# A change to a kernel

A Trainium2 kernel in raw Bass. Each change is traced through the code before it is run; then its result is given, and at the end why.

## The inputs

From the reference program:

~~~python
D_MODEL = 1024
BATCH = 1
SEQ = 256
DEPTH = 1
N_META = 16
D_MIX = 2 * D_MODEL
EPS = 1e-6
HG_WIDTH = D_MIX // 2
HG_DK = 128
HG_HEADS = HG_WIDTH // 128
HG_DV = HG_WIDTH // HG_HEADS
HG_KEY = HG_HEADS * HG_DK
HG_CHUNK = 16
M2_WIDTH = D_MIX - HG_WIDTH
M2_HEADDIM = 64
M2_HEADS = M2_WIDTH // M2_HEADDIM
M2_STATE = 128
M2_GROUPS = 2
M2_HPG = M2_HEADS // M2_GROUPS
M2_GN = M2_GROUPS * M2_STATE
M2_XBC = M2_WIDTH + 2 * M2_GN
M2_CONV = 4
M2_CHUNK = 64
DT_MIN = 1e-3
DT_MAX = 1e-1
D_FF = 2816
FFN_CONV = 3
PROJ_SIZES = (HG_KEY, HG_KEY, HG_WIDTH, HG_WIDTH, M2_WIDTH, M2_XBC, M2_HEADS)
D_PROJ = sum(PROJ_SIZES)
PROJ_SPLITS = tuple(int(v) for v in np.cumsum(PROJ_SIZES)[:-1])
GRID_W = 64
CTX_LEN = 256
CONV_WIDTH = D_MODEL // 2
RET_HEADS = 4
RET_HEAD_DIM = (D_MODEL - CONV_WIDTH) // RET_HEADS
RET_WIDTH = RET_HEADS * RET_HEAD_DIM
MIX_WIDTH = CONV_WIDTH + RET_WIDTH
RET_CHUNK = 128
ROPE_BASE = 10000.0
N_EXPERTS = 16
EC_CAPACITY_FACTOR = 2
RMS_EPS = 1e-6
def setup_inputs(seed=0):
    out = dict(first_inputs(seed))
    for name, value in second_inputs(seed + 1).items():
        if name != "x":
            out[name + "_2"] = value
    return out
def setup_inputs(seed=0):
    import zlib
    import numpy as np
    out = dict(_drawn_inputs(seed))
    spreads = {}
    factors = {'hg_lb_logits': 4.429,
     'post_ffn_g_2': 4.024,
     'conv_b_2': 3.062,
     'ret_norm_g_2': 3.85,
     'b_router_2': 4.817}
    for name, (base, spread) in spreads.items():
        noise = np.random.default_rng([zlib.crc32(name.encode()), seed]).standard_normal(out[name].shape)
        drawn = base * np.exp(spread * noise) if base else spread * noise
        out[name] = jnp.asarray(drawn.astype(out[name].dtype))
    for name, factor in factors.items():
        out[name] = (out[name] * factor).astype(out[name].dtype)
    return out
~~~

## The kernel

This version passes the check below. Parts that the changes do not touch are left out, as marked.

~~~python
from contextlib import ExitStack
import numpy as np
import concourse.bass as bass
from concourse import mybir
F32 = mybir.dt.float32
F32R = mybir.dt.float32r
U32 = mybir.dt.uint32
ACT = mybir.ActivationFunctionType
ALU = mybir.AluOpType
AX = mybir.AxisListType.X
P = 128
D = 1024
KT = D // P
META, SEQ = 16, 256
T = META + SEQ
WINDOWS = [(0, 128), (128, 128), (256, 16)]
LEVELS = [16, 32, 64, 128]
HEADS = 8
# ... lines 19 to 21 left out
L = 256
RH = 4
NE, CAP, DE = 16, 32, 2048
RING = 6
RING1 = 5
HB = 4
UNIT = 4096
# ... lines 29 to 31 left out
NPROJ = 52
# ... lines 33 to 77 left out
    put("slot", np.tile(np.arange(1, CAP + 1, dtype=np.float32)[None], (P, 1)))
# ... lines 79 to 86 left out
class Steps:
    def __init__(self, engine, sem):
        self.engine, self.sem, self.n, self.turn = engine, sem, 0, 0
# ... lines 90 to 94 left out
    def link(self, ins):
        self(ins)
        self.wait()
# ... lines 98 to 100 left out
    def close(self, turns, steps):
# ... lines 102 to 108 stand in the diff
        sems = {}
        def ev(name):
            if name not in sems:
                sems[name] = ctx.enter_context(nc.semaphore("s_" + name))
            return sems[name]
# ... lines 114 to 116 left out
        ring = sb("ring", [P, RING, UNIT])
        arena = sb("arena", [P, WORDS])
        uT = sb("uT", [P, KT, T])
# ... lines 120 to 125 left out
        hT = sb("hT", [P, KT, T])
        par = sb("par", [P, 4 * P])
        mod = sb("mod", [P, 48, 2])
        cond = sb("cond", [P, KT, 32])
        ones = sb("ones", [P, P])
        ones4 = sb("ones4", [P, P])
        ones1 = sb("ones1", [P, P])
        eps = sb("eps", [P, 1])
        bc = sb("bc", [P, 2, 2 * L])
        small = sb("small", [P, 256])
# ... lines 136 to 138 left out
        ps = ctx.enter_context(nc.psum_tensor("ps", [P, 8, 512], F32))
# ... lines 140 to 155 left out
        ident = cs("ident")
        def pc(name, i=0, n=1):
            b, at, rows = PAR[name]
            return par[:, b * P + at + i:b * P + at + i + n]
# ... lines 160 to 175 left out
        uhi = A.take(KT, T)
# ... lines 177 to 218 left out
        mixed = A.take(KT, L)
        mx = A.take(KT, L)
# ... lines 221 to 231 left out
        Gt = A.take(L)
        xs = A.take(KT, CAP)
        sa = A.take(512)
        he = A.take(512)
# ... lines 236 to 241 stand in the diff
            return ring[:, u % RING1, :]
# ... lines 243 to 246 left out
        def kview(w):
            return w.rearrange("(k p) c -> p k c", p=P)
# ... lines 249 to 260 left out
        u_up = []
# ... lines 262 to 270 left out
        U0 = len(units)
        slot_count = [0] * RING
        ready_at = []
# ... lines 274 to 276 left out
        def slot_ready(u):
            return ev(f"slot{u % RING1}_loaded")
# ... lines 279 to 286 left out
        for half in range(2):
# ... lines 288 to 314 left out
        def _(sp):
# ... lines 316 to 335 left out
            def more_parameters():
# ... lines 337 to 350 left out
                for half in range(2):
                    load(bcast8[64 * half:64 * half + 64, 0:8],
                         a["m2_d"].rearrange("o (k two) -> o two k", two=2)[:, half, :].to_broadcast([64, 8]), "small_loaded",
                         allow_slow_non_contiguous=True)
                load(bcast8[:, 8:24], a["b_router_2"].to_broadcast([P, 16]), "small_loaded")
# ... lines 356 to 363 stand in the diff
                if u == u_up[6]:
                    sp.wait_ge(ev("out_done"), 1)
                    load(ctok[:], a["ctx_2"][0].rearrange("(w p) c -> p w c", p=P), "ctx_loaded")
# ... lines 367 to 402 stand in the diff
            def open_tile(name):
# ... lines 404 to 408 left out
            def done(mm):
                mm.then_inc(ev("tiles_done"), 1)
            def weights(u):
                pe.wait_ge(slot_ready(u), ready_at[u])
            def used(u_count=1):
                pe.wait_ge(ev("tiles_done"), opened[0])
                pe.nop().then_inc(ev("units_used"), u_count)
            def group(pairs, o):
                for i, (l, r) in enumerate(pairs):
                    mm = pe.matmul(o, l, r, start=i == 0, stop=i == len(pairs) - 1)
                return mm
            def split_products(name, o, xhi, xlo, k0=0, first=True, last=True, x_ready=None, ks=None):
                c = CH[name]
                pe.wait_ge(ev("w_lo"), c + 1)
                hi, lo = r_(rounded(c)), r_(chunks[c][1])
                nk = hi.shape[1]
                for k in ks or range(nk):
                    if x_ready is not None:
                        pe.wait_ge(ev("u_tiles"), x_ready + k + 1)
                    pe.matmul(o, hi[:, k, :], r_(xhi(k0 + k)), start=first and k == 0, stop=False)
                    mm = pe.matmul(o, hi[:, k, :], r_(xlo(k0 + k)), start=False, stop=False)
                    if k == nk - 1:
                        mm.then_inc(ev("hi_used"), 1)
                    mm = pe.matmul(o, lo[:, k, :], r_(xhi(k0 + k)), start=False, stop=last and k == nk - 1)
                return mm
# ... lines 434 to 448 left out
            def turn_parameters(blocks):
                for b in blocks:
                    n = PAR_ROWS[b]
                    mm = pe.transpose(ps[:, 3 if b == 0 else 4, b * P:b * P + n], prow[0:n, b, :], ident[0:n, 0:n])
                mm.then_inc(ev("par_turned"), 1)
# ... lines 454 to 461 stand in the diff
                    pe.wait_ge(ev("mod_done"), n)
# ... lines 463 to 526 left out
            def hg_turn(h):
# ... lines 528 to 539 left out
                for l in range(4):
                    q = hg_B[:, b, max(l - 1, 0), :]
                    for w in range(2):
                        s = slice(w * P, w * P + P)
# ... lines 544 to 555 stand in the diff
                pe.matmul(ps[:, 6, 256:T], hg_v[0:16, 2, :], hg_P2[0:16, :], start=True, stop=False)
                pe.matmul(ps[:, 6, 256:T], hg_S[:, 1, :], hg_B[:, b, 3, 256:T], start=False, stop=True).then_inc(ev("hg_out"), 1)
            def hg_mean(h):
                pe.wait_ge(ev("hg_squared"), h + 1)
                pe.matmul(ps[:, 7, 0:T], ones1[:], hg_sq, start=True, stop=True).then_inc(ev("hg_mean"), 1)
# ... lines 561 to 567 stand in the diff
                    pe.wait_ge(ev("small_loaded"), 16 * 8)
# ... lines 569 to 585 left out
                    norm_sum("mz0", T, lambda k: proj[:, TX + k, :], ones4, 4)
# ... lines 587 to 599 stand in the diff
            for k in range(3):
                split_products(f"ob{k}", early[k][:, 0:T], lambda i: proj[:, TX + i, :], lambda i: proj[:, TZ + i, :], last=False, ks=range(4))
# ... lines 602 to 606 left out
            for half in range(2):
                for k in range(KT):
# ... lines 609 to 614 stand in the diff
                        pe.wait_ge(ev("m2_normed"), 2)
                    late = half == 0 and k < 3
                    o = early[k] if late else open_tile(f"o{'ba'[half]}{k}")
                    thi, tlo = ((TX, TZ), (TF_, TQ))[half]
                    done(split_products(f"o{'ba'[half]}{k}", o[:, 0:T], lambda i: proj[:, thi + i, :], lambda i: proj[:, tlo + i, :],
                                        first=not late, ks=range(4, KT) if late else None))
                    if m == 3:
                        pe.wait_ge(ev("tiles_done"), TN[f"o{'ba'[half]}{k}"] + 1)
                        pe.nop().then_inc(ev("units_used"), 1)
# ... lines 624 to 631 stand in the diff
                    done(split_products(f"f{2 * i + s}", o[:, 0:T], lambda k: uhi2[:, k, :], lambda k: uT[:, k, :],
                                        x_ready=None if i or s else KT))
# ... lines 634 to 649 left out
            for k in range(KT):
# ... lines 651 to 657 left out
                done(mm)
# ... lines 659 to 666 stand in the diff
# ... lines 667 to 679 left out
            def rotate(j):
# ... lines 681 to 683 left out
                src, n = (pq[:, j, :], L) if j < RH else (pk[:, j - RH, :], 2 * L)
# ... lines 685 to 706 left out
            def ret_mean(h, which):
# ... lines 708 to 710 left out
                src = ry[:, h, :] if which == 0 else rr[:, 1, 0:L]
                pe.matmul(ps[:, 3, 0:L], ones1[:], src, start=True, stop=True).then_inc(ev("ret_mean"), 1)
            for r in range(28):
# ... lines 714 to 722 left out
                if r in (17, 20, 23, 26):
# ... lines 724 to 731 stand in the diff
# ... lines 732 to 757 left out
# ... lines 758 to 763 stand in the diff
            for b in range(4):
                pe.matmul(ps[:, 4 + b, :], ident, zeros, start=True, stop=False, skip_group_check=True)
            pe.wait_ge(ev("router_steps"), 2 + 1)
# ... lines 767 to 775 stand in the diff
                    group([(h2tok[:, w, k * P:k * P + P], sel[:, w, e, :]) for w in range(2)], ps[:, 3, k * CAP:k * CAP + CAP])
# ... lines 777 to 796 left out
                for i in range(4):
                    s = (8 + i) % RING
                    pe.wait_ge(ev(f"slot{s}_loaded"), e * 32 + (slot_count[s] + 16 * (1 + (8 + i) // RING)))
                    w = ring[:, s, :].rearrange("p (j c) -> p j c", j=4)
                    for half in range(2):
                        for j in range(4):
                            mm = pe.matmul(ps[32 * j:32 * j + 32, half, :], heT[:, i, 32 * j:32 * j + 32], w[:, j, 512 * half:512 * half + 512],
# ... lines 804 to 823 stand in the diff
            def evict(name, dst, n, fn, rows=P, **kw):
                act.wait_ge(ev("tiles_done"), TN[name] + 1)
                act.activation(dst, bank_of(name)[0:rows, 0:n], fn, **kw).then_inc(ev("tiles_freed"), 1)
# ... lines 827 to 871 left out
            act.activation(small[:, 0:16], small[:, 0:16], ACT.Exp).then_inc(ev("lb_exp"), 1)
            root("n1", T)
# ... lines 874 to 881 stand in the diff
# ... lines 882 to 912 left out
            def hg_keys(h):
                act.wait_ge(ev("hg_turned"), h + 1)
                act.activation(hg_ke, ps[:, 7, 0:256].rearrange("p (w c) -> p w c", w=2), ACT.Copy).then_inc(ev("hg_ke"), 1)
            def hgrn(j):
                h = (j - 32) // 3
                if (j - 32) % 3 == 0 and 1 <= h <= HEADS:
                    act.wait_ge(ev("hg_head"), h)
                    act.activation(r_(proj[:, TF_ + h - 1, :]), proj[:, TQ + h - 1, :], ACT.Copy).then_inc(ev("hg_hi"), 1)
# ... lines 921 to 929 stand in the diff
                    act.wait_ge(ev("hg_out"), h + 1)
                    act.activation(hg_sq, ps[:, 6, 0:T], ACT.Square).then_inc(ev("hg_squared"), 1)
                if (j - 32) % 3 == 2:
                    act.wait_ge(ev("hg_mean"), h + 1)
                    act.activation(hg_lf, ps[:, 7, 0:T], ACT.Sqrt, bias=eps[:]).then_inc(ev("hg_root"), 1)
# ... lines 935 to 941 left out
            for j in range(NPROJ):
# ... lines 943 to 963 left out
                fn = {0: ACT.Silu, 1: ACT.Sigmoid, 2: ACT.Copy, 3: ACT.Silu, 4: ACT.Silu}.get(unit_ // 2, ACT.Copy)
# ... lines 965 to 972 stand in the diff
            act.wait_ge(ev("mz1_done"), 1)
            act.activation(bc[:, 0, 0:T], ps[:, 3, 0:T], ACT.Sqrt, bias=eps[:]).then_inc(ev("root"), 1)
# ... lines 975 to 982 left out
            for k in range(KT):
                act.wait_ge(ev("stream_tiles"), 2 * KT + k + 1)
                act.activation(uT[:, k, :], hT[:, k, :], ACT.Square).then_inc(ev("squares"), 1)
            root("n2", T)
# ... lines 987 to 994 stand in the diff
            for i in range(FT):
                for s in range(2):
# ... lines 997 to 1001 left out
                    act.activation(fc[:, i % 2, s, :], bank_of(f"f{2 * i + s}")[:, 0:T], ACT.Identity, scale=pc("ffw2", m),
                                   bias=pc("ffb", m)).then_inc(ev("ffn_tap"), 1)
# ... lines 1004 to 1020 left out
            for k in range(KT):
# ... lines 1022 to 1024 left out
                act.activation(uT[:, k, :], hT[:, k, :], ACT.Square).then_inc(ev("squares"), 1)
# ... lines 1026 to 1033 stand in the diff
            root("n4", L)
            for k in range(KT):
                act.wait_ge(ev("mod_scaled"), k + 1)
                act.activation(hx[:, k, 0:L], hx[:, k, 0:L], ACT.Identity, bias=mod[:, k, 0:1]).then_inc(ev("mod_tiles"), 1)
# ... lines 1038 to 1053 left out
            for r in range(28):
                n, m = divmod(r, 4)
                width = 2 * L if n in (1, 2) else L
                dst = (pq, pk, pv, pcg, pu, pg, pb)[n][:, m, :]
# ... lines 1058 to 1064 left out
                if r in (17, 20, 23, 26):
# ... lines 1066 to 1073 stand in the diff
            root("n5", L)
            for k in range(KT):
                act.wait_ge(ev("x_tiles"), KT + k + 1)
                act.activation(uT[:, k, 0:L], hT[:, k, 0:L], ACT.Square).then_inc(ev("squares"), 1)
            root("n6", L)
            for k in range(KT):
                act.wait_ge(ev("mod_scaled"), KT + k + 1)
                act.activation(h2[:, k, :], h2[:, k, :], ACT.Identity, bias=mod[:, 24 + k, 0:1]).then_inc(ev("mod_tiles"), 1)
            act.wait_ge(ev("router_steps"), 1)
            act.activation(aff[:], aff[:], ACT.Exp).then_inc(ev("soft_exp"), 1)
# ... lines 1084 to 1091 stand in the diff
                act.wait_ge(ev("hidden_turned"), e + 1)
# ... lines 1093 to 1112 stand in the diff
        def _(dve):
            st = Steps(dve, ev("dve_steps"))
            tt, ts, stt = dve.tensor_tensor, dve.tensor_scalar, dve.scalar_tensor_tensor
# ... lines 1116 to 1144 left out
            def normed(name, turn, hi):
                inverse_root(T)
                for k in range(KT + 1):
                    if k < KT:
                        stt(uT[:, k, :], hT[:, k, :], pc(name, k), bc[:, 1, 0:T], ALU.mult, ALU.mult).then_inc(ev("u_full"), 1)
                    if k:
# ... lines 1151 to 1159 stand in the diff
            def mod_add(n):
                dve.wait_ge(ev("mod_turned"), n + 1)
                tt(mod[:, 4 * n:4 * n + 4, :], ps[:, 3, 0:8].rearrange("p (b c) -> p b c", c=2),
                   pc("bada", 4 * n, 4).unsqueeze(2).to_broadcast([P, 4, 2]), ALU.add).then_inc(ev("mod_done"), 1)
# ... lines 1164 to 1332 left out
            def hgrn(j):
                h = (j - 32) // 3
                if (j - 32) % 3 == 0 and 1 <= h <= HEADS:
                    dve.wait_ge(ev("hg_hi"), h)
                    tt(r_(proj[:, TQ + h - 1, :]), proj[:, TQ + h - 1, :], f_(proj[:, TF_ + h - 1, :]), ALU.subtract).then_inc(ev("hg_lo"), 1)
                if j < 32 or h >= HEADS:
                    return
                if (j - 32) % 3 == 0:
                    hg_values(h)
                    hg_mask(h)
                    if h + 1 < HEADS:
                        hg_cumulate(h + 1)
                if (j - 32) % 3 == 1:
                    hg_states(h)
                    if h + 1 < HEADS:
                        hg_decay(h + 1)
                if (j - 32) % 3 == 2:
                    hg_finish(h)
            for j in range(NPROJ):
# ... lines 1352 to 1375 left out
                if j == 30:
                    dve.wait_ge(ev("m2_out"), 8)
                    st(dve.memset(hg_P, 0.0))
# ... lines 1379 to 1393 stand in the diff
            hgrn(52)
            def add_tile(name, k, n=T):
# ... lines 1396 to 1398 left out
                tt(hT[:, k, 0:n], hT[:, k, 0:n], bank_of(name)[:, 0:n], ALU.add).then_inc(ev("tiles_freed"), 1)
                dve.wait_ge(ev("tiles_freed"), TN[name] + 1)
                dve.nop().then_inc(ev("stream_tiles"), 1)
            for k in range(KT):
                if 1 <= k <= 5:
                    hgrn(52 + k)
                add_tile(f"ob{k}", k)
# ... lines 1406 to 1413 stand in the diff
# ... lines 1414 to 1455 left out
            for k in range(KT):
# ... lines 1457 to 1465 stand in the diff
                stt(hx[:, k, 0:L], hT[:, k, 0:L], gain[:, k, 0:1], bc[:, 1, 0:L], ALU.mult, ALU.mult).then_inc(ev("mod_scaled"), 1)
# ... lines 1467 to 1469 left out
            def rotate(j):
                src, n = (pq[:, j, :], L) if j < RH else (pk[:, j - RH, :], 2 * L)
# ... lines 1472 to 1521 left out
            for r in range(28):
# ... lines 1523 to 1542 left out
                if r == 24:
                    for h in range(3):
# ... lines 1545 to 1552 stand in the diff
                    dve.wait_ge(ev("tiles_freed"), TN["w0"])
# ... lines 1554 to 1566 stand in the diff
            inverse_root(L)
            dve.wait_ge(ev("x_tiles"), KT + KT)
            for k in range(KT):
                stt(h2[:, k, :], hT[:, k, 0:L], small[:, 144 + k:145 + k], bc[:, 1, 0:L], ALU.mult, ALU.mult).then_inc(ev("mod_scaled"), 1)
# ... lines 1571 to 1597 left out
            for w in range(2):
                st(tt(selg[:, w], sel[:, w], aff[:, w, :].unsqueeze(2).to_broadcast([P, NE, CAP]), ALU.mult))
# ... lines 1600 to 1607 stand in the diff
                for w in range(2):
                    st(dve.tensor_copy(sg4[:, w], selg[:, w, e, :].unsqueeze(1).to_broadcast([P, 4, CAP])))
# ... lines 1610 to 1619 left out
                dve.wait_ge(ev("units_used"), e * 12 + (U0 + 12))
                dve.tensor_copy(ye[:, 512:1024], ps[:, 1, :]).then_inc(ev("y_other"), 1)
                dve.wait_ge(ev("y_other"), e + 1)
                dve.wait_ge(ev("y_half"), e + 1)
# ... lines 1624 to 1642 stand in the diff
         "post_ffn_g_2", "w_in_2", "conv_w_2", "conv_b_2", "ret_decay_logit_2", "ret_norm_g_2", "w_out_2",
         "w_router_2", "b_router_2", "w_gate_2", "w_up_2", "w_down_2"]
# ... lines 1645 to 1655 left out
~~~

## The check

Each version is built for the chip and then run in the instruction-level simulator with its race detector on. The run must end, and the outputs must be finite and agree with the reference within bounds. A version can fail by a data race, a semaphore race, a deadlock, NaN or inf, wrong values, a read of memory that it has not written, or a refusal by the build. The simulator fills memory that was never written with NaN and refuses most reads of bytes that still belong to an earlier tile.

## Change 1, to the kernel above

~~~diff
--- before.py
+++ after.py
@@ -102,7 +102,7 @@
         assert self.n - self.start == steps, (self.n - self.start, steps)
         self.turn = 0
         self.n += (turns - 1) * steps
-def build(nc, a, out, stop=99):
+def build(nc, a, out):
     with ExitStack() as ctx:
         def sb(name, shape, dt=F32):
             return ctx.enter_context(nc.sbuf_tensor(name, shape, dt))
@@ -236,6 +236,8 @@
         heT = A.take(4, P)
         ye = A.take(D)
         assert A.at <= hx_at
+        gtok = mixed.rearrange("p k l -> p (k l)")[:, 0:D]
+        ysq = mixed.rearrange("p k l -> p (k l)")[:, D:2 * D]
         A = Arena(hx_at + 2 * KT * L)
         otok = A.take(2, D)
         def slot(u):
@@ -356,8 +358,7 @@
                 load(bcast8[:, 24:32], a["ret_decay_logit_2"].rearrange("o d h -> o (d h)").to_broadcast([P, 8]), "small_loaded")
                 load(wsm[:, 0], kview(w_in)[:, :, 6656:6672], "small_loaded")
                 load(wsm[:, 1], kview(a["w_router_2"][0]), "small_loaded")
-            last = {1: 0, 2: 25, 4: 25, 5: 29, 6: 46}.get(stop, U0)
-            for u in range(last):
+            for u in range(U0):
                 stream(u)
                 if u == 1:
                     more_parameters()
@@ -367,36 +368,30 @@
                 if u == u_dn[1][1]:
                     sp.wait_ge(ev("units_used"), u_up[-1] + 1)
                     load(dist[:].rearrange("p a b -> p (a b)"), a["dist"], "dist_loaded")
-            if stop < 9:
-                for u in range(max(0, last - RING), last):
-                    sp.wait_ge(slot_ready(u), ready_at[u])
-                if last > u_up[6]:
-                    sp.wait_ge(ev("ctx_loaded"), 16)
-            if stop >= 9:
-                def expert_unit(used, e, i, after=0):
-                    s = i % RING
-                    if i < 8:
-                        w = a["w_gate_2" if i < 4 else "w_up_2"][0, after:][e]
-                        src = kview(w)[:, 2 * (i % 4):2 * (i % 4) + 2, :]
-                        dst = ring[:, s, :].rearrange("p (k c) -> p k c", k=2)
-                    else:
-                        w = a["w_down_2"][0].rearrange("e f c -> (e f) c")[bass.ds(e * DE, DE), :]
-                        src = w.rearrange("(j b p) c -> b p j c", b=4, p=P)[i - 8]
-                        dst = ring[:, s, :].rearrange("p (j c) -> p j c", j=4)
-                    sp.wait_ge(ev("units_used"), used)
-                    sp.dma_start(dst, src).then_inc(ev(f"slot{s}_loaded"), 16)
-                for i in range(RING):
-                    before = [u for u in range(U0) if u % RING1 == i]
-                    expert_unit(before[-1] + 1 if before else U0 - RING1, 0, i)
-                with sp.Fori(0, NE - 1) as e:
-                    for i in range(RING, 12 + RING):
-                        expert_unit(e * 12 + (U0 + i - RING + 1), e, i % 12, i // 12)
-                for i in range(RING, 12):
-                    expert_unit((NE - 1) * 12 + (U0 + i - RING + 1), NE - 1, i)
-                for w in range(2):
-                    sp.wait_ge(ev("out_ready"), w + 1)
-                    sp.dma_start(out[0, w * P:w * P + P, :], otok[:, w, :]).then_inc(ev("stored"), 16)
-                sp.wait_ge(ev("stored"), 32)
+            def expert_unit(used, e, i, after=0):
+                s = i % RING
+                if i < 8:
+                    w = a["w_gate_2" if i < 4 else "w_up_2"][0, after:][e]
+                    src = kview(w)[:, 2 * (i % 4):2 * (i % 4) + 2, :]
+                    dst = ring[:, s, :].rearrange("p (k c) -> p k c", k=2)
+                else:
+                    w = a["w_down_2"][0].rearrange("e f c -> (e f) c")[bass.ds(e * DE, DE), :]
+                    src = w.rearrange("(j b p) c -> b p j c", b=4, p=P)[i - 8]
+                    dst = ring[:, s, :].rearrange("p (j c) -> p j c", j=4)
+                sp.wait_ge(ev("units_used"), used)
+                sp.dma_start(dst, src).then_inc(ev(f"slot{s}_loaded"), 16)
+            for i in range(RING):
+                before = [u for u in range(U0) if u % RING1 == i]
+                expert_unit(before[-1] + 1 if before else U0 - RING1, 0, i)
+            with sp.Fori(0, NE - 1) as e:
+                for i in range(RING, 12 + RING):
+                    expert_unit(e * 12 + (U0 + i - RING + 1), e, i % 12, i // 12)
+            for i in range(RING, 12):
+                expert_unit((NE - 1) * 12 + (U0 + i - RING + 1), NE - 1, i)
+            for w in range(2):
+                sp.wait_ge(ev("out_ready"), w + 1)
+                sp.dma_start(out[0, w * P:w * P + P, :], otok[:, w, :]).then_inc(ev("stored"), 16)
+            sp.wait_ge(ev("stored"), 32)
         @block.tensor
         def _(pe):
             opened = [0]
@@ -454,8 +449,6 @@
             pe.wait_ge(ev("par_loaded"), 16 * PAR_LOADS[0])
             turn_parameters([0])
             norm_sum("n1", T, lambda k: uT[:, k, :])
-            if stop <= 1:
-                return
             def ada(n):
                 weights(u_ada[n])
                 if n:
@@ -544,12 +537,13 @@
                         pe.matmul(ps[:, 4 + l // 2, (l % 2) * 256 + w * P:(l % 2) * 256 + w * P + P], keys[l][:, s], q[:, s], start=True, stop=True)
                 pe.wait_ge(ev("hg_v"), h + 1)
                 pe.matmul(ps[0:16, 6, 384:400], hg_K0[:, b, 256:T], hg_B[:, b, 0, 256:T], start=True, stop=True).then_inc(ev("hg_scores"), 1)
-            def hg_out(h):
-                b = h % 2
+            def hg_updates(h):
                 pe.wait_ge(ev("hg_ke"), h + 1)
                 for w in range(2):
                     mm = pe.matmul(ps[:, 7, w * P:w * P + P], hg_ke[:, w, :], hg_v[:, w, :], start=True, stop=True)
                 mm.then_inc(ev("hg_update"), 1)
+            def hg_out(h):
+                b = h % 2
                 pe.wait_ge(ev("hg_masked"), h + 1)
                 pe.matmul(ps[:, 6, 0:128], hg_v[:, 0, :], hg_P[:, 0, :], start=True, stop=True)
                 group([(hg_v[:, 1, :], hg_P[:, 1, :]), (hg_S[:, 0, :], hg_B[:, b, 3, 128:256])], ps[:, 6, 128:256])
@@ -561,7 +555,11 @@
             def hgrn(j):
                 h = (j - 32) // 3
                 if j >= 32 and h < HEADS:
-                    (hg_turn, hg_out, hg_mean)[(j - 32) % 3](h)
+                    (hg_turn, hg_updates, hg_mean)[(j - 32) % 3](h)
+            def hgrn_inside(j):
+                h = (j - 32) // 3
+                if j >= 32 and h < HEADS and (j - 32) % 3 == 1:
+                    hg_out(h)
             for j in range(NPROJ):
                 n, m = divmod(j, 4)
                 if j == 12:
@@ -587,13 +585,14 @@
                 if m == 2 and n:
                     turn_mod(n - 1)
                 o = open_tile(f"p{j}")
-                done(split_products(f"p{j}", o[:, 0:T], lambda k: uhi[:, k, :], lambda k: uT[:, k, :], x_ready=None if j else 0))
+                x, late_x = (lambda k: uhi[:, k, :], lambda k: uT[:, k, :]), None if j else 0
+                split_products(f"p{j}", o[:, 0:T], *x, last=False, x_ready=late_x, ks=range(4))
+                hgrn_inside(j)
+                done(split_products(f"p{j}", o[:, 0:T], *x, first=False, x_ready=late_x, ks=range(4, KT)))
                 if m == 3:
                     used()
                     if n < 12:
                         ada(n)
-            if stop <= 2:
-                return
             hgrn(52)
             pe.wait_ge(ev("m2_normed"), 1)
             early = [open_tile(f"ob{k}") for k in range(3)]
@@ -609,6 +608,7 @@
                     cb, m = divmod(k, 4)
                     if half == 0 and k:
                         hgrn(52 + k)
+                        hgrn_inside(52 + k)
                     if half == 1 and k == 0:
                         pe.wait_ge(ev("hg_lo"), HEADS)
                     if half == 0 and k == 0:
@@ -624,8 +624,6 @@
             norm_sum("n2", T, lambda k: uT[:, k, :])
             pe.wait_ge(ev("tiles_freed"), opened[0] - 1)
             pe.nop().then_inc(ev("out_done"), 1)
-            if stop <= 5:
-                return
             for i in range(FT):
                 for s in range(2):
                     o = open_tile(f"f{2 * i + s}")
@@ -659,8 +657,6 @@
                 if m == 3:
                     used(3)
             norm_sum("n3", T, lambda k: uT[:, k, :])
-            if stop <= 6:
-                return
             norm_sum("n4", L, lambda k: uT[:, k, 0:L])
             def in2(r):
                 n, m = divmod(r, 4)
@@ -724,8 +720,6 @@
                     ret_mean((r - 17) // 3, 0)
                 if r in (18, 21, 24, 27):
                     ret_mean((r - 18) // 3, 1)
-            if stop <= 7:
-                return
             for k in range(KT):
                 cb, m = divmod(k, 4)
                 o = open_tile(f"w{k}")
@@ -758,6 +752,18 @@
             for w in range(2):
                 mm = pe.transpose(ps[0:16, 3, 128 + w * P:128 + w * P + P], aff[:, w, :], ident)
             mm.then_inc(ev("router_products"), 1)
+            pe.wait_ge(ev("gain7"), 1)
+            for n in range(6):
+                if n >= 3:
+                    pe.wait_ge(ev("tok_copied"), n - 2)
+                for m in range(4):
+                    k = (n % 2) * 4 + m
+                    o = ps[:, n % 3, m * P:m * P + P]
+                    if n < 4:
+                        mm = pe.transpose(o, hT[:, k, (n // 2) * P:(n // 2) * P + P], ident)
+                    else:
+                        mm = pe.matmul(o, small[:, 152 + k:153 + k].to_broadcast([P, P]), ident, start=True, stop=True)
+                mm.then_inc(ev("tok_turned"), 1)
             pe.wait_ge(ev("h2tok_copied"), 4)
             pe.wait_ge(ev("zeros"), 1)
             zeros = uT[:].rearrange("p a b -> p (a b)")[:, 0:512]
@@ -767,9 +773,8 @@
             for w in range(2):
                 mm = pe.transpose(ps[:, 3, w * 16:w * 16 + 16], rtk[0:16, 3, w * P:w * P + P], ident[0:16, 0:16])
             mm.then_inc(ev("router_products"), 1)
-            if stop <= 8:
-                return
             pe.wait_ge(ev("sel_ready"), 1)
+            pe.wait_ge(ev("tok_copied"), 6)
             with pe.Fori(0, NE) as e:
                 pe.wait_ge(ev("sg4_ready"), e + 1)
                 for k in range(KT):
@@ -804,20 +809,13 @@
                                            start=i == 0, stop=i == 3)
                     mm.then_inc(ev("units_used"), 1)
                 pe.wait_ge(ev("y_ready"), e + 1)
-                for k in range(KT):
-                    mm = pe.matmul(ps[:, 4 + k // 2, (k % 2) * L:(k % 2) * L + L], ye[:, k * P:k * P + P], Gt, start=False, stop=False, skip_group_check=True)
+                for b in range(4):
+                    w, half = divmod(b, 2)
+                    mm = pe.matmul(ps[:, 4 + b, :], Gt[:, w * P:w * P + P], ye[:, half * 512:half * 512 + 512], start=False, stop=False, skip_group_check=True)
                 mm.then_inc(ev("scattered"), 1)
             for b in range(4):
-                mm = pe.matmul(ps[:, 4 + b, :], ident, zeros, start=False, stop=True, skip_group_check=True)
+                mm = pe.matmul(ps[:, 4 + b, 0:2], ident, zeros[:, 0:2], start=False, stop=True, skip_group_check=True)
                 mm.then_inc(ev("experts_done"), 1)
-            pe.wait_ge(ev("sq7"), 2)
-            group([(ones[:], mixed[:, k, :]) for k in range(KT)], ps[:, 0, 0:L]).then_inc(ev("mean7"), 1)
-            for w in range(2):
-                for k in range(KT):
-                    if w == 0:
-                        pe.wait_ge(ev("x_tiles"), 2 * KT + k + 1)
-                    mm = pe.transpose(ps[:, 4 + 2 * w + k // 4, (k % 4) * P:(k % 4) * P + P], hT[:, k, w * P:w * P + P], ident)
-                mm.then_inc(ev("y_turned"), 1)
         @block.scalar
         def _(act):
             st = Steps(act, ev("act_steps"))
@@ -874,8 +872,6 @@
             round_weights("p0")
             round_stream(uhi, 0)
             round_weights("p1")
-            if stop <= 1:
-                return
             def conv_silu(t):
                 act.wait_ge(ev("m2_conv_sum"), t + 1)
                 act.activation(proj[:, TX + t, :], m2_t[:, t % 2, :], ACT.Silu).then_inc(ev("m2_conv"), 1)
@@ -921,9 +917,9 @@
                 if j < 32 or h >= HEADS:
                     return
                 if (j - 32) % 3 == 0:
+                    hg_keys(h)
                     if h + 1 < HEADS:
                         hg_log(h + 1)
-                    hg_keys(h)
                     if h + 1 < HEADS:
                         hg_exps(h + 1)
                 if (j - 32) % 3 == 1:
@@ -965,8 +961,6 @@
                 evict(f"p{j}", proj[:, 4 * unit_ + m, :], T, fn)
                 act.wait_ge(ev("tiles_freed"), TN[f"p{j}"] + 1)
                 act.nop().then_inc(ev("proj_tiles"), 1)
-            if stop <= 2:
-                return
             round_weights("ob0")
             gate_squares(1)
             round_weights("ob2")
@@ -987,8 +981,6 @@
             round_weights("f1")
             act.wait_ge(ev("out_done"), 1)
             round_stream(uhi2, 1)
-            if stop <= 5:
-                return
             def act_round(i):
                 act.wait_ge(ev("act_full"), i + 1)
                 act.activation(r_(act_hi[:, i, :]), act_[:, i, :], ACT.Copy).then_inc(ev("act_hi"), 1)
@@ -1026,8 +1018,6 @@
                 if k < KT - 1:
                     round_weights(f"d{k + 1}.2")
             root("n3", T)
-            if stop <= 6:
-                return
             for k in range(KT):
                 act.wait_ge(ev("x_tiles"), k + 1)
                 act.activation(uT[:, k, 0:L], hT[:, k, 0:L], ACT.Square).then_inc(ev("squares"), 1)
@@ -1066,8 +1056,6 @@
                     ret_square((r - 17) // 3)
                 if r in (18, 21, 24, 27):
                     ret_root((r - 18) // 3)
-            if stop <= 7:
-                return
             for k in range(KT):
                 act.wait_ge(ev("mx_tiles"), k + 1)
                 act.activation(uT[:, k, 0:L], mx[:, k, :], ACT.Square).then_inc(ev("squares"), 1)
@@ -1084,8 +1072,10 @@
             act.wait_ge(ev("router_products"), 1 + 1)
             for i in range(4):
                 act.activation(h2tok[:, i // 2, (i % 2) * 512:(i % 2) * 512 + 512], ps[:, 4 + i, :], ACT.Copy).then_inc(ev("h2tok_copied"), 1)
-            if stop <= 8:
-                return
+            for n in range(6):
+                dst = otok[:, n // 2, (n % 2) * 512:(n % 2) * 512 + 512] if n < 4 else gtok[:, (n - 4) * 512:(n - 4) * 512 + 512]
+                act.wait_ge(ev("tok_turned"), n + 1)
+                act.activation(dst, ps[:, n % 3, :], ACT.Copy).then_inc(ev("tok_copied"), 1)
             with act.Fori(0, NE) as e:
                 act.wait_ge(ev("units_used"), e * 12 + (U0 + 4))
                 act.activation(sa, ps[:, 0, :], ACT.Silu).then_inc(ev("gate_silu"), 1)
@@ -1093,20 +1083,17 @@
                 act.activation(heT[:], ps[:, 2, :].rearrange("p (b c) -> p b c", b=4), ACT.Copy).then_inc(ev("heT_ready"), 1)
                 act.wait_ge(ev("units_used"), e * 12 + (U0 + 12))
                 act.activation(ye[:, 0:512], ps[:, 0, :], ACT.Copy).then_inc(ev("y_half"), 1)
-            for b in range(2):
-                act.wait_ge(ev("mx7"), 2 * b + 2)
-                act.activation(mixed[:, 4 * b:4 * b + 4, :], mx[:, 4 * b:4 * b + 4, :], ACT.Square).then_inc(ev("sq7"), 1)
-            act.wait_ge(ev("mean7"), 1)
-            act.activation(bc[:, 0, 0:L], ps[:, 0, 0:L], ACT.Sqrt, bias=eps[:]).then_inc(ev("root7"), 1)
-            act.wait_ge(ev("y_turned"), 1)
-            act.activation(otok[:, 0, 512:1024], ps[:, 5, :], ACT.Copy).then_inc(ev("out_half"), 1)
-            act.wait_ge(ev("y_turned"), 2)
-            act.activation(otok[:, 1, 512:1024], ps[:, 7, :], ACT.Copy).then_inc(ev("out_half"), 1)
+            for w in range(2):
+                act.wait_ge(ev("experts_done"), 2 * w + 2)
+                if w:
+                    act.wait_ge(ev("y_squared"), 1)
+                act.activation(ysq.rearrange("p (a b) -> p a b", a=2), ps[:, 4 + 2 * w:6 + 2 * w, :], ACT.Square,
+                               accum_out=small[:, 200 + w:201 + w]).then_inc(ev("y_squared"), 1)
+                act.wait_ge(ev("y_squared"), w + 1)
+                act.activation(small[:, 202 + w:203 + w], small[:, 200 + w:201 + w], ACT.Sqrt, scale=1.0 / D, bias=eps[:]).then_inc(ev("y_root"), 1)
         @block.gpsimd
         def _(pool):
             for c, (_, w) in enumerate(chunks):
-                if stop <= 1 and c > 1 or stop == 2 and c >= NPROJ or stop == 5 and c >= NPROJ + 16:
-                    return
                 pool.wait_ge(ev("w_hi"), c + 1)
                 pool.tensor_tensor(r_(w), w, f_(rounded(c)), ALU.subtract).then_inc(ev("w_lo"), 1)
         @block.vector
@@ -1151,9 +1138,6 @@
                         dve.wait_ge(ev("u_hi"), KT * turn + k)
                         tt(r_(uT[:, k - 1, :]), uT[:, k - 1, :], f_(hi[:, k - 1, :]), ALU.subtract).then_inc(ev("u_tiles"), 1)
             normed("norm1", 0, uhi)
-            if stop <= 1:
-                dve.wait_ge(ev("u_tiles"), 8)
-                return
             def mod_row(n):
                 dve.wait_ge(ev("units_used"), 2 * n + 2)
                 dve.tensor_copy(mrow, ps[:, 3, :]).then_inc(ev("mod_row"), 1)
@@ -1379,15 +1363,13 @@
                     st.link(dve.memset(hg_P2, 0.0))
                     hg_cumulate(0)
                     hg_decay(0)
+                hgrn(j)
                 if j == 51:
                     m2_rest(0)
-                hgrn(j)
                 if j == 48:
                     m2_gate(0)
                 if j == 50:
                     m2_norm(0)
-            if stop <= 2:
-                return
             m2_gate(1)
             m2_norm(1)
             m2_rest(1)
@@ -1406,8 +1388,6 @@
             for k in range(KT):
                 add_tile(f"oa{k}", k)
             normed("norm2", 1, uhi2)
-            if stop <= 5:
-                return
             gain = small[:, 128:144].rearrange("p (k c) -> p k c", c=2)
             def act_rest(i):
                 dve.wait_ge(ev("act_hi"), i + 1)
@@ -1457,9 +1437,6 @@
                 st.link(stt(hT[:, k, :], hT[:, k, :], pc("fin", k), bc[:, 1, 0:T], ALU.mult, ALU.mult))
                 st.link(dve.tensor_copy(uT[:, k, 0:L], hT[:, k, META:T]))
                 dve.tensor_copy(hT[:, k, 0:L], uT[:, k, 0:L]).then_inc(ev("x_tiles"), 1)
-            if stop <= 6:
-                dve.wait_ge(ev("x_tiles"), 8)
-                return
             inverse_root(L)
             dve.wait_ge(ev("ctx_mean"), 1)
             for k in range(KT):
@@ -1545,8 +1522,6 @@
                         ret_gate(h)
             ret_gate(3)
             conv_gate(3)
-            if stop <= 7:
-                return
             for k in range(KT):
                 dve.wait_ge(ev("tiles_done"), TN[f"w{k}"] + 1)
                 if k == 0:
@@ -1554,13 +1529,13 @@
                 dve.tensor_copy(mx[:, k, :], bank_of(f"w{k}")[:, 0:L]).then_inc(ev("tiles_freed"), 1)
                 dve.wait_ge(ev("tiles_freed"), TN[f"w{k}"] + 1)
                 dve.nop().then_inc(ev("mx_tiles"), 1)
-            def post(name, gate):
-                st(tt(small[:, 128:136], mod[:, gate:gate + 8, 0], pc(name, 0, 8), ALU.mult))
             def onto_stream():
                 for k in range(KT):
                     st.link(stt(mx[:, k, :], mx[:, k, :], small[:, 128 + k:129 + k], bc[:, 1, 0:L], ALU.mult, ALU.mult))
                     tt(hT[:, k, 0:L], hT[:, k, 0:L], mx[:, k, :], ALU.add).then_inc(ev("x_tiles"), 1)
-            post("postm", 16)
+            st(tt(small[:, 128:136], mod[:, 16:24, 0], pc("postm", 0, 8), ALU.mult))
+            st.link(tt(small[:, 152:160], mod[:, 40:48, 0], pc("postf", 0, 8), ALU.mult))
+            dve.nop().then_inc(ev("gain7"), 1)
             st(stt(small[:, 144:152], mod[:, 32:40, 0], 1.0, pc("pref", 0, 8), ALU.add, ALU.mult))
             inverse_root(L)
             onto_stream()
@@ -1600,8 +1575,6 @@
             st.wait()
             dve.wait_ge(ev("h2tok_copied"), 4)
             dve.nop().then_inc(ev("sel_ready"), 1)
-            if stop <= 8:
-                return
             SX = 4
             with dve.Fori(0, NE) as e:
                 st.loop(e, SX)
@@ -1624,19 +1597,14 @@
                 dve.nop().then_inc(ev("y_ready"), 1)
                 dve.wait_ge(ev("scattered"), e + 1)
             st.close(NE, SX)
-            post("postf", 40)
-            for b in range(4):
-                dve.wait_ge(ev("experts_done"), b + 1)
-                dve.tensor_copy(mx[:, 2 * b:2 * b + 2, :], ps[:, 4 + b, :].rearrange("p (a c) -> p a c", a=2)).then_inc(ev("mx7"), 1)
-            dve.wait_ge(ev("mx7"), 4)
-            dve.wait_ge(ev("root7"), 1)
-            st.link(dve.reciprocal(bc[:, 1, 0:L], bc[:, 0, 0:L]))
-            onto_stream()
             for w in range(2):
-                dve.wait_ge(ev("y_turned"), w + 1)
-                st.link(dve.tensor_copy(otok[:, w, 0:512], ps[:, 4 + 2 * w, :]))
-                dve.wait_ge(ev("out_half"), w + 1)
-                dve.nop().then_inc(ev("out_ready"), 1)
+                dve.wait_ge(ev("y_root"), w + 1)
+                st.link(dve.reciprocal(small[:, 204 + w:205 + w], small[:, 202 + w:203 + w]))
+                y = ps[:, 4 + 2 * w:6 + 2 * w, :]
+                t = mx.rearrange("p k l -> p (k l)")[:, w * D:w * D + D].rearrange("p (a b) -> p a b", a=2)
+                st.link(stt(t, y, small[:, 204 + w:205 + w], gtok.rearrange("p (a b) -> p a b", a=2), ALU.mult, ALU.mult))
+                o = otok[:, w, :].rearrange("p (a b) -> p a b", a=2)
+                tt(o, o, t, ALU.add).then_inc(ev("out_ready"), 1)
 NAMES = ["x", "meta_tokens", "norm1_w", "w_in", "hg_lb_logits", "hg_norm_w", "m2_conv_w", "m2_conv_b", "m2_dt_bias",
          "m2_a_log", "m2_d", "m2_norm_w", "w_out", "norm2_w", "ffn_w_up", "ffn_conv_w", "ffn_conv_b", "ffn_w_down",
          "final_norm_w", "c_2", "ctx_2", "c_ctx_2", "w_ada_2", "b_ada_2", "pre_mix_g_2", "post_mix_g_2", "pre_ffn_g_2",
~~~

### Trace

1. Hunks in order.
- `build` loses `stop`, and every early return goes.
- `gtok` and `ysq` are the two 1024-word halves of `mixed`.
- The SP expert stream is only dedented.
- PE: `hg_out` splits into `hg_updates` (bank 7) and `hg_out` (bank 6). `hgrn_inside` puts the latter in the middle of tile `p{j}`, and after the loop calls it at `52 + k`.
- PE: six tiles go to banks 0-2 behind `gain7`, with `tok_turned`/`tok_copied`.
- PE: the scatter is transposed, closing matmuls shrink to two columns, and the mean and final transposes go.
- ACT: `hg_keys` moves before `hg_log`. Copies into `otok`/`gtok` are new. The tail becomes a Square with `accum_out` and a Sqrt on `small[:, 200:204]`.
- DVE: `hgrn(j)` moves before `m2_rest(0)`. Gains sit in `small[:, 152:160]`. The tail is rewritten with `small[:, 204:206]`, `mx` and `otok`.

2. `stop`. All printed uses go together. SP's `last` becomes U0, its old value for stop=99, and the removed waits ran only for `stop < 9`. The caller is among lines left out.

3. Halved `split_products`. First half: `ks=range(4)`, `first` True, so start is set at k=0 only; no stop and no `hi_used`, since `k == nk - 1` is k=7. Second half: `first=False`, k=4..7, stop and one `hi_used` at k=7. `done` wraps only the second half, so `tiles_done` rises once. For j=0, `late_x` is 0, giving waits on `u_tiles` 1..4 then 5..8, as before. Counts hold.

4. Does bank 6 inside an open group spoil it? `p{j}` accumulates in its own tile; the hg matmuls write bank 6. Start clears bits only in its own bank and quadrants, as the Trainium skill states in "PSUM — Partial Sum Buffer". Old code already kept tiles open in this phase while using 4-7, and bank 3 is used by mod rows. The tile map behind `bank_of` is left out, but the new order adds a problem only if a tile shared bank 6, where the following k=4 matmul would lose its sum. The old code had bank 6 `hg_out` results awaiting ACT and DVE while `p{j}` was written; a shared bank would have destroyed them. That closes it.

5. `hg_out` waits. h=0: j=33 runs `hg_updates(0)`, which waits `hg_ke` 1 and increments `hg_update` to 1. The first half of `p33` follows, then `hg_out(0)` waits `hg_masked` 1. `hg_S` is read with no separate wait, in both versions; the increment of `hg_masked` is in lines left out. If it came before the `hg_S` write, the old order would have had the same exposure, and that kernel passed the detector. The update still precedes the wait, and the read is now later.

6. Can `p{j}` deadlock? New need: its `w_lo` must arrive before `hg_out(h)`, while ACT's `hgrn(j)` waits `hg_out` h+1. `w_lo` follows `w_hi`, from ACT's rounding. `p0` and `p1` are rounded up front, so rounding runs ahead and `p33` should be rounded by an ACT step before 33. The exact call is in lines left out. DVE's step 33 must not wait for `p33`: the old PE ran `hg_out` before `p33` and would have hung on such a wait. No cycle appears.

7. Middle and last trips. j=42 gives h=3, remainder 1: updates, half tile, out. j=51 gives h=6, remainder 1. `hgrn(52)` is `hg_mean(6)`. k=1 gives 53, `hg_turn(7)`; k=2 gives 54, `hg_updates(7)` then `hgrn_inside(54)` runs `hg_out(7)`; k=3 gives 55, the mean. All eight heads get one `hg_out`. `hg_mean(h)` overwrites bank 7 after `hg_squared`, which follows `hg_out`, `hg_masked` and thus the state read of step 5.

8. ACT order. `hg_keys(h)` needs `hg_turned` h+1, from PE step 32+3h, for which head h was prepared a round earlier. DVE's `hg_cumulate(h + 1)` comes after `hg_values(h)` and `hg_mask(h)` in its step, so a later `hg_log(h+1)` only delays it. Its `hg_ke` buffer: `hg_turned` h+1 comes behind updates h-1 on PE, where matmuls complete in order. On DVE at j=51, `hgrn` needs `hg_update` 7, which PE gives before `p51`; PE asks for `m2_normed` only after the loop. Both close.

9. `gain7`. `st.link` of the `152:160` write waits for its step before the nop, so PE sees the gains. The next `st(stt(...144:152...))` touches other columns. The `w{k}` copies out of their tile banks are waited through `tiles_freed` before this point. `hT` is final: DVE waits `x_tiles` 2·KT before making `h2`, which feeds `aff`, which feeds the preceding router transposes.

10. Six tiles. n=0,1: window 0, k 0-3 and 4-7; n=2,3: window 1. n=4,5: `small[:, 152+k]` broadcast against `ident` gives out[m, c] = gain[c] in every row, matching `gtok`. Reuse: n=3 waits `tok_copied` 1, n=4 waits 2, n=5 waits 3. ACT copies only after its h2tok copies, whose `router_products` 2 PE has already issued. PE then waits `tok_copied` 6 before experts use banks 0-2. Transposes are fp32 in and out, 4 × 128 columns = 512, one bank.

11. Do `gtok` and `otok` survive the experts? Formerly `mixed` and `otok` were written only after them; now they live across the loop. `Gt` to `ye` are 256+256+512+512+512+1024 = 3072 words, asserted to end by `hx_at`; `otok` starts at `hx_at + 2 * KT * L`, so it lies above them. Whether `Arena` restarts between `mx` and `Gt`, and where `sel`, `selg` and `h2tok` sit, is in lines left out. The printed sequence takes `mixed`, `mx`, then `Gt` from `A`; no overlap is shown. This stays the largest open point.

12. Scatter. lhsT is `Gt[:, w*P:...]`, rhs `ye[:, half*512:...]`, so the output is [token, d], bank 4 + 2w + half. This matches `ps[:, 4 + 2 * w:6 + 2 * w, :]` at the tail. All four banks start from `ident @ zeros` with start over 512 columns, so later matmuls add. The closing matmuls add zero on two columns; data elsewhere is complete. Could a reader be refused the other columns? `skip_group_check=True` is set, and the chip's `last_mm` has no effect; the Trainium skill says nothing of a simulator rule.

13. Tail orders. `experts_done` 2 frees banks 4-5 for ACT while PE is in 6-7; 4 frees those. ACT's w=1 Square reads 6-7 while DVE, after `y_root` 1, reads 4-5: no shared bank. `ysq` is rewritten after `y_squared` 1. `accum_out` is read after `y_squared` w+1, Sqrt uses scale 1/D and `eps`, and DVE reads after `y_root` w+1. DVE's product takes one PSUM tensor, `gtok` and a pointer scalar; it links before the add. `otok` and `gtok` reach DVE through `tok_copied`, PE and `scattered`. `out_ready` rises once per window, as SP waits.

14. Arithmetic: the old tail normalised y by RMS over D, multiplied by the post gain and added `hT`; the new one does the same by token rows. `small[:, 152:160]` and `200:206` fit in 256 columns; other users, if any, are left out.

15. Weighing: no printed line yields a fault. The riskiest new access is `gtok`/`otok` living across the expert loop; PE's `tok_copied` 6 orders it, and the placement is only partly visible. The second risk is the narrow closing matmul. The forecast is a pass.

Verdict before the run: it passes the check (chance of passing: 80 in 100).

### Result

The version passed the check.

## Why change 1 passed

A near version failed with a data race:

~~~text
PsumBankConflict: PSUM bank conflict (core 0): PE WRITE(ps) and the earlier Activation READ(ps) both use PSUM bank 0, partitions 0-31, and nothing orders them: the earlier instruction is Activation instruction #549 and engine PE is only synchronized with Activation instructions through #548.
Prior Instruction I-6926 : ACT Activation wait:S[s_tok_turned]>=4 out=[dt.float32@arena_set+17824:[[22800, 128], [1, 512]]] in=[dt.float32@ps_set:[[4096, 128], [1, 512]], 0, 1, 0] func=ActivationFunctionType.Copy  update:S[s_tok_copied]++1
[cut]
~~~

From that version to this one (the hunks that bear on the fault; 21 others are left out):

~~~diff
--- before.py
+++ after.py
@@ -791,7 +774,6 @@
                 mm = pe.transpose(ps[:, 3, w * 16:w * 16 + 16], rtk[0:16, 3, w * P:w * P + P], ident[0:16, 0:16])
             mm.then_inc(ev("router_products"), 1)
-            if stop <= 8:
-                return
             pe.wait_ge(ev("sel_ready"), 1)
+            pe.wait_ge(ev("tok_copied"), 6)
             with pe.Fori(0, NE) as e:
                 pe.wait_ge(ev("sg4_ready"), e + 1)
~~~

The easiest break is the reuse of PSUM banks 0-2 after the six new token tiles. ACT drains them with `act.activation(dst, ps[:, n % 3, :], ACT.Copy)`. Inside PE's loop, n=5 waits for only `tok_copied` 3, so the copies n=3 and n=4 (banks 0 and 1) may still run when the expert loop starts writing those banks.

`sel_ready` does not cover this. DVE raises it after `h2tok_copied` 4, and ACT issues the six copies after those four. The line that holds is `pe.wait_ge(ev("tok_copied"), 6)`, before PE's `Fori`.

The near version differs from this one by that wait and by the `stop` plumbing. Its message names the ACT copy waiting for `s_tok_turned` >= 4, which is n=3 in bank 0, #549, with PE synchronized only through #548. That is exactly `tok_copied` 3. The PE write is cut from the message; likely it is the expert product that `sa` later reads from bank 0.

The deciding rule comes from the message and from the PSUM page: two engines may not touch one bank and quadrant unordered. On trn2 that page describes a hardware error with mostly wrong data for the reader.

The other tail accesses are ordered by `experts_done`, `y_squared` and `y_root`, with `st.link` on DVE and `out_ready` for SP's store.

The trace in hindsight. The forecast was right. Step 10 decided it: it counts the reuse waits as 1, 2 and 3 and then has PE wait for `tok_copied` 6 before the experts use banks 0-2. Step 15 ranks the placement of `gtok` and `otok` first, yet cites that same wait. 

Steps 4, 5, 6, 8 and 11 rest partly on left-out lines: the bank map, `hg_masked` against `hg_S`, the rounding schedule, the DVE helpers and the arena layout. The pass settles for the simulator that none of these breaks the run. It also settles step 12's doubt about the two-column closing matmuls.

To carry over. When a rotating set of PSUM banks is handed to a later phase, count which copies the in-loop waits leave outstanding, and look for a wait on the full count, or another wait that covers those copies, before that phase first writes their banks.
